# A change to a kernel

A Trainium2 kernel in raw Bass. Each change is traced through the code before it is run; then its result is given, and at the end why.

## The inputs

From the reference program:

~~~python
D_MODEL = 1024
BATCH = 1
SEQ = 256
DEPTH = 2
CHUNK = 64
N_A = DEPTH // 2
N_B = DEPTH - N_A
RET_HEADS = 4
RET_DK = D_MODEL // RET_HEADS
RET_DV = 2 * RET_DK
RET_V = RET_HEADS * RET_DV
MLA_HEADS = 8
QK_NOPE = 128
QK_ROPE = 64
V_HEAD = 128
Q_LORA = 256
KV_LORA = 128
Q_BLOCK = 128
N_EXPERTS = 16
N_GROUPS = 4
EXPERTS_PER_GROUP = N_EXPERTS // N_GROUPS
TOP_K = 2
D_EXPERT = 512
ROPE_THETA = 10000.0
EPS = 1e-6
kernel_name = "yoco_retention_mla_grouped_moe"
_drawn_inputs = setup_inputs
def setup_inputs(seed: int = 0) -> dict:
    key = jax.random.key(seed)
    ks = jax.random.split(key, 32)
    f32 = jnp.float32
    D = D_MODEL
    def nrm(k, shape, fan_in, mult=1.0):
        return jax.random.normal(k, shape, f32) * (mult * fan_in ** -0.5)
    def gain(k, shape):
        return 1.0 + 0.02 * jax.random.normal(k, shape, f32)
    offset = jax.random.randint(ks[2], (BATCH, 1), 0, 4096, dtype=jnp.int32)
    positions = offset + jnp.arange(SEQ, dtype=jnp.int32)[None, :]
    return {
        "x": jax.random.normal(ks[0], (BATCH, SEQ, D), f32),
        "c": jax.random.normal(ks[1], (BATCH, D), f32),
        "positions": positions,
        "w_mod": nrm(ks[3], (DEPTH, D, 6 * D), D, 0.5),
        "b_mod": 0.02 * jax.random.normal(ks[4], (DEPTH, 6 * D), f32),
        "norm_mix": gain(ks[5], (DEPTH, D)),
        "norm_ffn": gain(ks[6], (DEPTH, D)),
        "ret_w_in": nrm(ks[7], (N_A, D, 2 * D + 2 * RET_V), D),
        "ret_w_out": nrm(ks[8], (N_A, RET_V, D), RET_V),
        "w_mod_kv": nrm(ks[9], (D, 2 * D), D, 0.5),
        "b_mod_kv": 0.02 * jax.random.normal(ks[10], (2 * D,), f32),
        "norm_kv": gain(ks[11], (D,)),
        "mla_w_kv_a": nrm(ks[12], (D, KV_LORA + QK_ROPE), D),
        "mla_kv_norm": gain(ks[13], (KV_LORA,)),
        "mla_w_kv_b": nrm(ks[14], (KV_LORA, MLA_HEADS * (QK_NOPE + V_HEAD)), KV_LORA),
        "mla_w_q_a": nrm(ks[15], (N_B, D, Q_LORA), D),
        "mla_q_norm": gain(ks[16], (N_B, Q_LORA)),
        "mla_w_q_b": nrm(ks[17], (N_B, Q_LORA, MLA_HEADS * (QK_NOPE + QK_ROPE)), Q_LORA),
        "mla_w_o": nrm(ks[18], (N_B, MLA_HEADS * V_HEAD, D), MLA_HEADS * V_HEAD),
        "router_w": nrm(ks[19], (D, N_EXPERTS), D),
        "router_b": 0.01 * jax.random.normal(ks[20], (N_EXPERTS,), f32),
        "moe_w_gate": nrm(ks[21], (DEPTH, N_EXPERTS, D, D_EXPERT), D),
        "moe_w_up": nrm(ks[22], (DEPTH, N_EXPERTS, D, D_EXPERT), D),
        "moe_w_down": nrm(ks[23], (DEPTH, N_EXPERTS, D_EXPERT, D), D_EXPERT),
        "final_norm": gain(ks[24], (D,)),
    }
def setup_inputs(seed=0):
    import zlib
    import numpy as np
    out = dict(_drawn_inputs(seed))
    spreads = {}
    factors = {'b_mod_kv': 4.69,
     'norm_kv': 8.0,
     'mla_kv_norm': 8.0,
     'mla_q_norm': 8.0,
     'final_norm': 2.86}
    for name, (base, spread) in spreads.items():
        noise = np.random.default_rng([zlib.crc32(name.encode()), seed]).standard_normal(out[name].shape)
        drawn = base * np.exp(spread * noise) if base else spread * noise
        out[name] = __import__('jax').numpy.asarray(drawn.astype(out[name].dtype))
    for name, factor in factors.items():
        out[name] = (out[name] * factor).astype(out[name].dtype)
    return out
~~~

## The kernel

This version passes the check below. Parts that the changes do not touch are left out, as marked.

~~~python
from contextlib import ExitStack
import numpy as np
import concourse.bass as bass
from concourse import mybir
F32 = mybir.dt.float32
I32 = mybir.dt.int32
ALU = mybir.AluOpType
ACT = mybir.ActivationFunctionType
AX = mybir.AxisListType
P = 128
D = 1024
KT = D // P
# ... lines 13 to 16 left out
MH, NOPE, ROPE, VH = 8, 128, 64, 128
HALF = ROPE // 2
QL, KVL = 256, 128
NE, NG, EG = 16, 4, 4
DE = 512
PAIRS = NE // 2
SLOTS = 64
ROUNDS = SEQ // SLOTS
CH = 64
SOFT = float(NOPE + ROPE) ** -0.5
RING = 6
C_IDENT = 0
C_TRI = C_IDENT + P
C_ONES = C_TRI + P
# ... lines 31 to 33 left out
C_ROW = C_SUM4 + NE
# ... lines 35 to 40 left out
C_ALL = C_DECAY + RH * SEQ
# ... lines 42 to 64 left out
MODV = [(0, 0), (0, 1), (0, 2), (0, 3), (0, 4), (0, 5), (2, 0), (2, 1)] + [(1, i) for i in range(6)]
FIRST_MOD = 4
# ... lines 67 to 74 stand in the diff
        FOLDED[(_v, _half)] = len(FOLDED) + 1
MOD_STORED = {}
for _v, _w in enumerate(MODV):
# ... lines 78 to 89 stand in the diff
    ROUND_MODS.append(list(range(_m, _m + MODS_PER_ROUND[_r])))
    _m += len(ROUND_MODS[-1])
    if _r >= EARLY:
        STREAM.append(("win", _r))
    if _r > EARLY:
# ... lines 95 to 111 stand in the diff
            return ctx.enter_context(nc.sbuf_tensor(name, shape, dt))
        def sem(name):
            return ctx.enter_context(nc.semaphore(name))
# ... lines 115 to 119 left out
        gate = sb("gate", [P, 4, D])
        part = sb("part", [P, 2, D])
        cst = sb("cst", [P, C_ALL])
        rows, late = acc[0:N_ROWS, 0, :], acc[0:N_LATE, 1, :]
        gains = sb("gains", [3, P])
        cols = sb("cols", [P, KT, N_ROWS])
        cols_n = sb("cols_n", [P, KT, N_ROWS])
        gcol = sb("gcol", [P, KT, N_LATE])
        gcol_n = sb("gcol_n", [P, KT, N_LATE])
        ffn_n = sb("ffn_n", [P, 2, 2, KT])
        ffn_scale = sb("ffn_scale", [P, KT])
        wrm = sb("wrm", [P, KT, 32])
        shifted = sb("shifted", [P, NE])
        fixed = sb("fixed", [P, NE])
        logit = sb("logit", [P, TT, NE])
        eps = sb("eps", [P, 1])
        lat_gain = sb("lat_gain", [P, 3])
# ... lines 137 to 142 stand in the diff
        msq, var, root, rstd = stat[:, 0:4], stat[:, 4:8], stat[:, 8:12], stat[:, 12:16]
# ... lines 144 to 147 left out
        cmp1 = sb("cmp1", [P, TT * NG * EG * EG])
# ... lines 149 to 159 left out
        row_id = sb("row_id", [P, 1], I32)
# ... lines 161 to 169 left out
        at = [0]
# ... lines 171 to 184 left out
        prod = take(1024).rearrange("p (f s) -> p f s", f=2)
        at[0] = spare
# ... lines 187 to 193 stand in the diff
        def yT(k):
# ... lines 195 to 198 left out
        at[0] = kept
# ... lines 200 to 209 left out
        at[0] = kept
        hnT = take(2048).rearrange("p (k s) -> p k s", s=SEQ)
        oT = hnT
# ... lines 213 to 227 left out
        bank = [ctx.enter_context(nc.psum_tensor(f"bank{i}", [P, 512], F32)) for i in range(8)]
        mla_bank = bank[4:] + bank[:4]
        att_bank = [mla_bank[7], mla_bank[0], mla_bank[5]]
        ident = cst[:, C_IDENT:C_IDENT + P]
        tri = cst[:, C_TRI:C_TRI + P]
        ones = cst[:, C_ONES:C_ONES + P]
        slots0 = cst[:, C_SLOT:C_SLOT + SLOTS]
        outs = [nc.dram_tensor(f"outs{l}", (2 * SEQ, D), F32, kind="Internal").ap() for l in range(2)]
        def tok(tt):
            return slice(tt * P, (tt + 1) * P)
# ... lines 238 to 241 left out
        landed = [[sem(f"landed{f}_{i}") for i in range(RING)] for f in range(2)]
# ... lines 243 to 245 left out
        x_in = [sem(f"x_in{i}") for i in range(TT)]
        small_in, pos_in, cst_in, decay_in, gb_in, fn_in, router_in = (
            sem(n) for n in ("small_in", "pos_in", "cst_in", "decay_in", "gb_in", "fn_in", "router_in"))
        raw_dve, raw_act = sem("raw_dve"), sem("raw_act")
        rows_turned, cols_copied, c_silu = (sem(n) for n in ("rows_turned", "cols_copied", "c_silu"))
        angles_ready, trig_ready = sem("angles_ready"), sem("trig_ready")
# ... lines 252 to 259 stand in the diff
            sem(n) for n in ("win_done", "rope_mult", "rope_done", "v_copied", "g_silu"))
        ret_scores, inner_ready, o_done, o_var, o_root, o_norm, yh_ready, yh_turned, yT_copied = (
            sem(n) for n in ("ret_scores", "inner_ready", "o_done", "o_var", "o_root", "o_norm",
                             "yh_ready", "yh_turned", "yT_copied"))
        mix_done, h_prod, h_ready = sem("mix_done"), sem("h_prod"), sem("h_ready")
        h_turned, ht_act, ht_dve, prep_ready, fixed_done, fixed_copied = (
# ... lines 266 to 277 left out
        kv_done, kv_act, kv_dve, qb_done, qb_act, qb_dve, kr_mult, kr_ready, qr_mult, qr_ready = (
            sem(n) for n in ("kv_done", "kv_act", "kv_dve", "qb_done", "qb_act", "qb_dve", "kr_mult",
                             "kr_ready", "qr_mult", "qr_ready"))
# ... lines 281 to 287 left out
        S = {n: sem(n) for n in MOE}
# ... lines 289 to 293 left out
            def step(self, eng, ins):
                self.n += 1
                ins.then_inc(self.s, 1)
                eng.wait_ge(self.s, self.n)
        block = ctx.enter_context(nc.Block())
        @block.sync
        def _(sp):
            def source(kind, n):
                if kind == "mod":
                    m, b = MODV[n // 2]
                    w = t["w_mod_kv"] if m == 2 else t["w_mod"][m]
                    if n < FIRST_MOD:
                        c = (1 - n % 2) * D + (n // 2) * 512
                        return w[:, c:c + 512].rearrange("(p k) n -> p k n", p=P)
                    return w[:, b * D:(b + 1) * D].rearrange("(p k) n -> p k n", p=P)[:, 4 * (n % 2):4 * (n % 2) + 4, :]
                if kind == "win":
                    b = WIN[n]
                    return t["ret_w_in"][0, :, b * 512:(b + 1) * 512].rearrange("(k p) n -> p k n", p=P)
                if kind == "wout":
                    return t["ret_w_out"][0, n * 512:(n + 1) * 512, :].rearrange("(p k) n -> p k n", p=P)
                if kind == "kva":
                    return t["mla_w_kv_a"].rearrange("(p k) n -> p k n", p=P)
                if kind == "qa":
                    return t["mla_w_q_a"][0].rearrange("(p k) n -> p k n", p=P)
                if kind == "kvb":
                    return t["mla_w_kv_b"].rearrange("(k p) n -> p k n", p=P)
                if kind == "qb":
                    return t["mla_w_q_b"][0].rearrange("(k p) n -> p k n", p=P)
                n = int(kind[2])
                return t["mla_w_o"][0, n * 512:(n + 1) * 512, :].rearrange("(k p) n -> p k n", p=P)
            def load(i, src, halves=(0, 1)):
                if len(src.shape) == 4:
                    dst = slot(i).rearrange("p (a k n) -> p a k n", a=2, k=2)
                    for f in halves:
                        sp.dma_start(dst[:, f], src[:, f]).then_inc(landed[f][i % RING], 16)
                    return
                k, n = src.shape[1], src.shape[2]
                dst = slot(i)[:, 0:k * n].rearrange("p (k n) -> p k n", k=k)
                for f in halves:
                    ks, ns = slice(0, k), slice(f * n // 2, (f + 1) * n // 2)
                    if k > 1:
                        ks, ns = slice(f * k // 2, (f + 1) * k // 2), slice(0, n)
                    sp.dma_start(dst[:, ks, ns], src[:, ks, ns]).then_inc(landed[f][i % RING], 16)
            def matrix(l, pair, j):
                w = t[("moe_w_gate", "moe_w_up", "moe_w_down")[j // 2]][l]
                w = w[bass.ds(pair * 2 + j % 2, 1)]
                if j < 4:
# ... lines 341 to 347 stand in the diff
                if (kind, n) == ("wout", 3):
                    s, v = mix_done, 4
                sp.wait_ge(s, v)
# ... lines 351 to 370 left out
            for l in range(2):
# ... lines 372 to 400 left out
                def freed(j, begun):
                    if j == 0:
                        sp.wait_ge(S["gate_done"], begun)
                    if j == 2:
                        sp.wait_ge(S["up_done"], begun * 2)
                    if j == 4:
                        sp.wait_ge(S["down_done"], begun * 2)
# ... lines 408 to 438 left out
                for f in range(2):
                    for j in range(4, 6):
                        load(base + 14 + j, matrix(l, 3, j), (f,))
                with sp.Fori(4, PAIRS) as pair:
                    begun = sp.value_load(bounds[l][0:1, bass.ds(pair, 1)], min_val=1, max_val=ROUNDS * PAIRS * (l + 1))
# ... lines 444 to 452 stand in the diff
            sp.wait_ge(stored, 16 * TT)
        @block.tensor
        def _(pe):
# ... lines 456 to 459 left out
            def keep_warm(n, b):
                for _ in range(n):
                    pe.matmul(bank[b][:], ones, cst[:, 0:512], start=True, stop=True)
# ... lines 463 to 494 left out
            def mod_fold(m):
                pe.wait_ge(mod_sum, m + 1)
                v, f = divmod(m, 2)
                for j in range(4):
# ... lines 499 to 524 stand in the diff
                for k in range(KT):
# ... lines 526 to 572 left out
            for r in range(EARLY, 12):
# ... lines 574 to 598 left out
                if r >= 4 and r % 2 == 0:
# ... lines 600 to 609 left out
                                        start=(f == 0), stop=(f == 1))
# ... lines 611 to 616 stand in the diff
                    pe.wait_ge(g_silu, 2 * hd + 2)
# ... lines 618 to 623 left out
            def wout(i, tt):
# ... lines 625 to 638 left out
            pe.wait_ge(o_norm, 8)
# ... lines 640 to 664 stand in the diff
                pe.matmul(b[:, 0:NE], ones, shifted[:], start=True, stop=True).then_inc(fixed_done, 1)
            fixed_logits(0, bank[4])
            def experts(l):
                n = 1 + 2 * l
                def turn_h(tt, f):
                    for j in range(4):
                        k = 4 * f + j
                        at = bank[(5, 6, 7, 4)[2 * tt + f]][:, j * P:(j + 1) * P]
                        if tt == 1 and f == 1 and j >= 2:
                            at = bank[6][:, (j - 2) * P:(j - 1) * P]
# ... lines 675 to 700 left out
                for tt in range(TT):
# ... lines 702 to 708 stand in the diff
                ins.then_inc(counted, 1)
                pe.matmul(bank[4][:, 0:TT * NE], tri, chosen[:].rearrange("p t e -> p (t e)"), start=True, stop=False)
                pe.matmul(bank[4][:, NE:2 * NE], ones, chosen[:, 0, :], start=False, stop=True).then_inc(ranked, 1)
                keep_warm(1, 5)
# ... lines 713 to 718 stand in the diff
                    chosen_slots = pick_last if last else pick
                    with pe.Fori(begin, end) as u:
                        pe.wait_ge(S["picked"], u + pair + (PAIRS - 1) * l + (0 if last else 1))
# ... lines 722 to 840 left out
            def item(name, k):
# ... lines 842 to 844 left out
            kva = item("kva", 0)[:, 0:KT * 192].rearrange("p (k n) -> p k n", k=KT)
            pe.wait_ge(xn_dve, 8)
            pe.wait_ge(xn_act, 8)
            for tt in range(TT):
                for k in range(KT):
# ... lines 850 to 856 stand in the diff
                    ins = pe.matmul(mla_bank[5][:, f * SEQ:(f + 1) * SEQ], kr_w[:, f, k, :], hnT[:, k, :],
                                    start=(k == 0), stop=(k == KT - 1))
            ins.then_inc(kr_raw, 1)
            qa = item("qa", 0)[:, 0:KT * QL].rearrange("p (k n) -> p k n", k=KT)
            pe.wait_ge(xn_dve, 12)
            pe.wait_ge(xn_act, 12)
            for tt in range(TT):
                for k in range(KT):
# ... lines 865 to 872 stand in the diff
            pe.wait_ge(lat_norm, 4)
            for j in range(2):
                for tt in range(TT):
                    ins = pe.transpose(mla_bank[0][:, (2 * j + tt) * P:(2 * j + tt + 1) * P], qn[:, tt, j * P:(j + 1) * P], ident)
            ins.then_inc(lat_turned, 1)
# ... lines 878 to 883 stand in the diff
            pe.wait_ge(kr_mult, 2)
# ... lines 885 to 890 left out
            qb = item("qb", 0)[:, 0:2 * 1536].rearrange("p (k h n) -> p k h n", k=2, h=MH)
# ... lines 892 to 931 left out
            def attend(hd):
# ... lines 933 to 937 left out
# ... lines 938 to 943 stand in the diff
# ... lines 944 to 955 left out
            for i in range(2):
                w = item(f"wo{i}", 0).rearrange("p (k n) -> p k n", k=4)
# ... lines 958 to 970 stand in the diff
            A = act.activation
            act.dma_start(cst[:, 0:C_DECAY], t["constants"][:, 0:C_DECAY]).then_inc(cst_in, 16)
            act.dma_start(rows[13:15, :], t["norm_mix"]).then_inc(small_in, 16)
            act.dma_start(posi, t["positions"].to_broadcast([P, SEQ])).then_inc(pos_in, 16)
# ... lines 975 to 999 left out
            def modulate(n, dst, which, shift):
                for b in (1, 3):
                    act.wait_ge(y_turned, 2 * n + b + 1)
                    for f in range(2):
                        k = 2 * b + f
                        A(dst[:, k, :], bank[4 + b][:, f * SEQ:(f + 1) * SEQ], ACT.Identity,
                          bias=modc[:, shift + k:shift + k + 1],
# ... lines 1007 to 1009 left out
            A(cpad[:, :, 0], cols[:, :, 0], ACT.Silu).then_inc(c_silu, 1)
            squares_of(0)
            def copy_head(hd, g):
                act.wait_ge(yh_turned, 2 * hd + g + 1)
# ... lines 1014 to 1019 stand in the diff
# ... lines 1020 to 1032 left out
            for r in range(12):
# ... lines 1034 to 1050 left out
                    copy_head(hd - 1, 1)
# ... lines 1052 to 1061 stand in the diff
                    act.wait_ge(rt_sq, 3 * l + sq)
                    A(root[:, tt:tt + 1], msq[:, sq - 1:sq], ACT.Sqrt, bias=bias, scale=1.0 / D).then_inc(rt_root, 1)
                def copy_turned(b, q):
                    act.wait_ge(h_turned, 4 * l + q + 1)
                    A(xnT[:, 4 * (q % 2):4 * (q % 2) + 4, tok(q // 2)], bank[b][:].rearrange("p (k s) -> p k s", k=4), ACT.Copy).then_inc(ht_act, 1)
# ... lines 1067 to 1075 stand in the diff
                copy_turned(6, 1)
                act.wait_ge(h_ready, 4 * l + 4)
                A(y[:, 1, 512:1024], h[:, 1, 512:1024], ACT.Square, accum_out=msq[:, 2:3]).then_inc(rt_sq, 1)
# ... lines 1079 to 1113 left out
            act.dma_start(gate[:, 0, :], t["final_norm"].unsqueeze(0).to_broadcast([P, D])).then_inc(fn_in, 16)
# ... lines 1115 to 1122 stand in the diff
            for tt in range(TT):
                act.wait_ge(qa_raw, 1)
                A(qn[:, tt, :], mla_bank[6][:, tt * QL:(tt + 1) * QL], ACT.Square, accum_out=msq[:, 2 + tt:3 + tt]).then_inc(lat_sq, 1)
            act.wait_ge(lat_ms, 2)
            A(root[:, 0:4], var[:, 0:4], ACT.Sqrt).then_inc(lat_root, 1)
# ... lines 1128 to 1152 left out
            def head_out(hd):
                act.wait_ge(att_o, hd + 1)
                A(oT[:, hd, :], mla_bank[3 + hd % 2][:, 0:SEQ], ACT.Copy).then_inc(oT_ready, 1)
            head_exp(0)
            for hd in range(MH):
                if hd + 1 < MH:
                    head_exp(hd + 1)
                head_turned(hd)
# ... lines 1161 to 1166 stand in the diff
        def _(dve):
# ... lines 1168 to 1204 left out
            def scales(which, scol, gain):
                scale_steps.step(dve, dve.scalar_tensor_tensor(scale[:, which, :], modc[:, scol:scol + 8], 1.0,
                                                               gain, ALU.add, ALU.mult))
# ... lines 1208 to 1245 left out
            dve.wait_ge(angles_ready, 1)
# ... lines 1247 to 1262 stand in the diff
                    else:
# ... lines 1264 to 1278 stand in the diff
                    if MODV[v - 1] in GATES:
                        gate_store(v - 1, 1)
                elif MODV[v] in GATES:
                    gate_store(v, 0)
# ... lines 1283 to 1300 left out
            for r in range(12):
# ... lines 1302 to 1324 left out
                if r >= 4 and r % 2 == 1:
# ... lines 1326 to 1337 left out
                    for tt in range(TT):
# ... lines 1339 to 1374 stand in the diff
                    s = slice(n * 512, (n + 1) * 512)
                    dve.wait_ge(mix_done, 4 * l + i + 1)
                    dve.tensor_tensor(acc[:, tt, s], bank[banks[i]][:], gate[:, 2 * l, s], ALU.mult).then_inc(h_prod, 1)
                for i in range(3):
                    weighted(i)
                dve.wait_ge(rt_root, 2 * l + 1)
                dve.reciprocal(rstd[:, 0:1], root[:, 0:1]).then_inc(rstd_ready, 1)
                dve.wait_ge(rt_sq, 3 * l + 2)
                dve.tensor_scalar(msq[:, 3:4], msq[:, 1:2], 1.0 / D, EPS, ALU.mult, ALU.add).then_inc(rstd_ready, 1)
                weighted(3)
                dve.wait_ge(h_prod, 4 * l + 4)
                s = slice(512, 1024)
                dve.tensor_tensor(h[:, 1, s], h[:, 1, s], acc[:, 1, s], ALU.add).then_inc(h_ready, 1)
            def experts(l):
# ... lines 1389 to 1450 left out
                dve.tensor_tensor(pick.rearrange("p t (e s) -> p t e s", e=2), slots0.unsqueeze(1).unsqueeze(1).to_broadcast(four),
                                  place[:, :, 0:2].unsqueeze(3).to_broadcast(four), ALU.is_equal).then_inc(S["picked"], 1)
# ... lines 1453 to 1456 left out
                own.step(dve, dve.scalar_tensor_tensor(two_last[:, 1], rank_last, 0.5, chosen_last, ALU.is_gt, ALU.mult))
# ... lines 1458 to 1463 stand in the diff
                    dve.sem_inc(S["h_added"], 1)
# ... lines 1465 to 1502 left out
                if l == 0:
                    own.step(dve, dve.tensor_copy(boundf[:, 0:1], boundf[:, PAIRS:PAIRS + 1]))
# ... lines 1505 to 1518 stand in the diff
            dve.wait_ge(lat_root, 1)
            own.step(dve, dve.reciprocal(rstd[:, 0:4], root[:, 0:4]))
            for tt in range(TT):
                dve.tensor_scalar(cn[:, tt, :], mla_bank[4][:, tt * KVL:(tt + 1) * KVL], rstd[:, tt:tt + 1], None, ALU.mult).then_inc(lat_norm, 1)
            for tt in range(TT):
                dve.tensor_scalar(qn[:, tt, :], mla_bank[6][:, tt * QL:(tt + 1) * QL], rstd[:, 2 + tt:3 + tt], None, ALU.mult).then_inc(lat_norm, 1)
# ... lines 1525 to 1536 stand in the diff
                for i in range(2):
# ... lines 1538 to 1543 stand in the diff
            def head_max(hd):
# ... lines 1545 to 1564 left out
            for hd in range(MH):
# ... lines 1566 to 1572 stand in the diff
                inverse_rms(4, tt)
                dve.scalar_tensor_tensor(acc[:, tt, :], h[:, tt, :], rstd[:, tt:tt + 1], gate[:, 0, :],
                                         ALU.mult, ALU.mult).then_inc(h_ready, 1)
        @block.gpsimd
        def _(pool):
# ... lines 1578 to 1597 left out
            def experts(l):
# ... lines 1599 to 1607 left out
                def scatter(src, ids, landed):
                    pool.indirect_dma_start(out=outs[l], out_offset=bass.IndirectOffsetOnAxis(ap=ids, axis=0), in_=src,
                                            in_offset=None, bounds_check=2 * SEQ - 1, oob_is_err=False, engine_sem=S["issued"]).then_inc(landed, 16)
# ... lines 1611 to 1674 left out
                with pool.Fori(bound(slice(PAIRS - 1, PAIRS), PAIRS - 1), bound(slice(PAIRS, PAIRS + 1), PAIRS)) as u:
                    hold(S["info_done"], u + 2)
                    pick_of(pick_last, slot_last[:], place[:, :, NE - 2:NE]).then_inc(S["picked"], 1)
                    hold(S["picked"], (PAIRS - 1) * l + PAIRS - 1 + u + 1)
                    pool.tensor_scalar(slot_last[:], slot_last[:], float(SLOTS), None, ALU.add).then_inc(S["slots_ready"], 1)
                    hold(S["slots_ready"], PAIRS * l + PAIRS - 1 + u + 1)
                    pool.sem_inc(S["row_ready"], 1)
                    scatter(part[:, 0, :], row_id[:, 0:1], S["scattered"])
                    hold(S["scattered"], u * 16 + 16 * (l + 2))
                pool.sem_inc(S["slots_ready"], 1)
            into_h(0)
            router_rows(0)
            experts(0)
            kva = slot(MLA_AT)[:, 0:KT * 192].rearrange("p (k n) -> p k n", k=KT)
            for f in range(2):
                pool.wait_ge(landed[f][MLA_AT % RING], 16 * (MLA_AT // RING + 1))
            for f in range(2):
                src = kva[:, :, KVL + f * HALF:KVL + (f + 1) * HALF]
# ... lines 1693 to 1729 left out
~~~

## The check

Each version is built for the chip and then run in the instruction-level simulator with its race detector on. The run must end, and the outputs must be finite and agree with the reference within bounds. A version can fail by a data race, a semaphore race, a deadlock, NaN or inf, wrong values, a read of memory that it has not written, or a refusal by the build. The simulator fills memory that was never written with NaN and refuses most reads of bytes that still belong to an earlier tile.

## Change 1, to the kernel above

~~~diff
--- before.py
+++ after.py
@@ -67,8 +67,9 @@
 N_MOD = 2 * len(MODV)
 MOD_COL = {0: 0, 1: 48, 2: 96}
 GATES = {(0, 2): 0, (0, 5): 1, (1, 2): 2, (1, 5): 3}
-ROWV = [v for v in MODV[FIRST_MOD // 2:] if v not in GATES]
-VECS = [(0, 3), (2, 0), (1, 0), (1, 3)]
+ROW_PAIRS = [(3, 4), (6, 7), (8, 9), (11, 12)]
+ROW_OF = {v: (g, r) for g, pair in enumerate(ROW_PAIRS) for r, v in enumerate(pair)}
+LATE_MOD = 20
 FOLDED = {}
 for _v, _w in enumerate(MODV):
     for _half in range(2 if _w in GATES or 2 * _v < FIRST_MOD else 1):
@@ -78,12 +79,11 @@
     for _half in range(2 if _w in GATES or 2 * _v < FIRST_MOD else 0):
         MOD_STORED[(_v, _half)] = len(MOD_STORED) + 1
 FOLDED_ALL = [max(n for (w, _), n in FOLDED.items() if w == v) for v in range(len(MODV))]
-LAST_ROW = max(v for v in range(len(MODV)) if MODV[v] not in GATES)
 N_ROWS, N_LATE = 15, 5
 WIN = [0, 2, 1, 3] + [b for h in range(RH) for b in (4 + h, 8 + h)]
 EARLY = 3
 STREAM = [("mod", 0), ("mod", 1), ("win", 0), ("win", 1), ("win", 2), ("mod", 2), ("mod", 3)]
-MODS_PER_ROUND = (0, 0, 1, 3, 2, 2, 2, 2, 2, 2, 2, 2)
+MODS_PER_ROUND = (0, 0, 0, 1, 2, 2, 2, 2, 2, 2, 2, 1)
 ROUND_MODS = []
 _m = FIRST_MOD
 for _r in range(12):
@@ -95,17 +95,17 @@
         STREAM += [("mod", m) for m in ROUND_MODS[-1]]
     elif _r == EARLY:
         STREAM += [("mod", m) for m in range(FIRST_MOD, _m)]
-LAST_MODS = list(range(_m, N_MOD))
-STREAM += [("wout", i) for i in range(3)] + [("mod", m) for m in LAST_MODS[:3]] + [("wout", 3)]
-STREAM += [("mod", m) for m in LAST_MODS[3:]]
+assert _m == LATE_MOD
+STREAM += [("wout", i) for i in range(4)]
 N_RET = len(STREAM)
 OUTSIDE = 4
 ARENA = 11520
-MOE_AT = [N_RET, N_RET + 6 * PAIRS - OUTSIDE + 6]
 MLA_AT = N_RET + 6 * PAIRS - OUTSIDE
-MLA_ITEMS = ["kva", "qa", "kvb", "qb", "wo0", "wo1"]
+MLA_ITEMS = [("kva", 0), ("qa", 0), ("kvb", 0), ("qb", 0)] + [("mod", m) for m in range(LATE_MOD, LATE_MOD + 6)]
+MLA_ITEMS += [("wo0", 0), ("wo1", 0)] + [("mod", m) for m in range(LATE_MOD + 6, N_MOD)]
+MOE_AT = [N_RET, MLA_AT + len(MLA_ITEMS)]
 AT = {item: i for i, item in enumerate(STREAM)}
-AT.update({(name, 0): MLA_AT + i for i, name in enumerate(MLA_ITEMS)})
+AT.update({item: MLA_AT + i for i, item in enumerate(MLA_ITEMS)})
 def build_kernel(nc, t, out):
     with ExitStack() as ctx:
         def sb(name, shape, dt=F32):
@@ -137,6 +137,8 @@
         cpad = sb("cpad", [P, KT, 32])
         modc = sb("modc", [P, 112])
         scale = sb("scale", [P, 5, KT])
+        turned = sb("turned", [P, len(ROW_PAIRS), 2, KT])
+        row_late = sb("row_late", [64, 512])
         wr = sb("wr", [P, KT, 32])
         br = sb("br", [P, NE])
         stat = sb("stat", [P, 32])
@@ -187,7 +189,7 @@
         qT = take(2048).rearrange("p (k s) -> p k s", s=SEQ)
         kT = take(2048).rearrange("p (k s) -> p k s", s=SEQ)
         vh = take(2048).rearrange("p (b t n) -> p b t n", b=2, t=TT)
-        modrow = prod[0:64, 0, :]
+        row_tile = [prod[0:64, 0, :], prod[0:64, 1, :], prod[0:64, 0, :], row_late[:]]
         on, sg = acc[:, :, 0:512], acc[:, :, 512:1024]
         yTs = [y[:].rearrange("p t d -> p (t d)").rearrange("p (k s) -> p k s", s=SEQ),
                yT_late]
@@ -252,8 +254,8 @@
         dstep = sem("dstep")
         squares, meansq, roots, y_ready = (sem(n) for n in ("squares", "meansq", "roots", "y_ready"))
         y_turned, xn_dve, xn_act = sem("y_turned"), sem("xn_dve"), sem("xn_act")
-        scales_ready, rows_copied, vecs_turned, vecs_ready = (
-            sem(n) for n in ("scales_ready", "rows_copied", "vecs_turned", "vecs_ready"))
+        scales_ready, rows_copied, vecs_turned, vecs_ready, vecs_in, ffn_added = (
+            sem(n) for n in ("scales_ready", "rows_copied", "vecs_turned", "vecs_ready", "vecs_in", "ffn_added"))
         mod_step, mod_sum, mod_folded, mod_stored = (
             sem(n) for n in ("mod_step", "mod_sum", "mod_folded", "mod_stored"))
         win_done, rope_mult, rope_done, v_copied, g_silu = (
@@ -341,7 +343,7 @@
                     return w.rearrange("e (p k) n -> p (e k) n", p=P)
                 return w.rearrange("e (a p k) n -> p (e a) k n", p=P, a=2)
             def released(i):
-                kind, n = STREAM[i] if i < N_RET else (MLA_ITEMS[i - MLA_AT], 0)
+                kind, n = STREAM[i] if i < N_RET else MLA_ITEMS[i - MLA_AT]
                 s, v = {"mod": (mod_sum, n + 1), "win": (win_done, 2 * n + 2), "wout": (wo_used, n + 1),
                         "kva": (kr_raw, 1), "qa": (qa_raw, 1), "kvb": (kv_done, 8), "qb": (qb_done, 6),
                         "wo0": (wo_used, 4), "wo1": (mix_done, 8)}[kind]
@@ -444,9 +446,12 @@
                     reload(base + 14, pair, begun)
                 if l == 0:
                     total = sp.value_load(bounds[l][0:1, PAIRS:PAIRS + 1], min_val=PAIRS, max_val=ROUNDS * PAIRS * (l + 1))
-                    for j, kind in enumerate(MLA_ITEMS):
-                        freed(j, total)
-                        load(MLA_AT + j, source(kind, 0))
+                    for j, (kind, n) in enumerate(MLA_ITEMS):
+                        if j < RING:
+                            freed(j, total)
+                        else:
+                            released(MLA_AT + j - RING)
+                        load(MLA_AT + j, source(kind, n))
             for tt in range(TT):
                 sp.wait_ge(h_ready, 8 + tt + 1)
                 sp.dma_start(out[0, tok(tt), :], acc[:, tt, :]).then_inc(stored, 16)
@@ -499,26 +504,38 @@
                     o = bank[(6, 6, 4, 5)[m]][:, 4 * f + j:4 * f + j + 1]
                     ins = pe.matmul(o, part[:, v, f * 512 + j * P:f * 512 + (j + 1) * P], ones[:, 0:1], start=True, stop=True)
                 ins.then_inc(mod_folded, 1)
-            def gate_sum(v, n):
-                if v > FIRST_MOD // 2 or n:
+            def gate_sum(v, n, b=None):
+                if b is None and (v > FIRST_MOD // 2 or n):
                     pe.wait_ge(mod_stored, MOD_STORED[(v, n)] - 1)
-                pe.matmul(bank[5][:], ones, part[:, v % 2, n * 512:(n + 1) * 512], start=True, stop=True).then_inc(mod_folded, 1)
+                b = bank[5] if b is None else b
+                pe.matmul(b[:], ones, part[:, v % 2, n * 512:(n + 1) * 512], start=True, stop=True).then_inc(mod_folded, 1)
+            def row_sum(v, b):
+                pe.wait_ge(mod_sum, 2 * v + 2)
+                at = C_ROW + P - 1 - ROW_OF[v][1]
+                for g in range(2):
+                    ins = pe.matmul(b[32 * g:32 * g + 32, :], cst[:, at:at + 32], part[:, v % 2, g * 512:(g + 1) * 512],
+                                    start=(ROW_OF[v][1] == 0), stop=(ROW_OF[v][1] == 1))
+                ins.then_inc(mod_folded, 1)
             def mod_gather(m):
                 v, half = divmod(m, 2)
                 if half == 0:
                     if MODV[v - 1] in GATES and 2 * (v - 1) >= FIRST_MOD:
                         gate_sum(v - 1, 1)
                     return
-                pe.wait_ge(mod_sum, m + 1)
                 if MODV[v] in GATES:
+                    pe.wait_ge(mod_sum, m + 1)
                     gate_sum(v, 0)
                     return
-                row = ROWV.index(MODV[v])
-                at = C_ROW + P - 1 - row
-                for g in range(2):
-                    ins = pe.matmul(bank[4][32 * g:32 * g + 32, :], cst[:, at:at + 32], part[:, v % 2, g * 512:(g + 1) * 512],
-                                    start=(row == 0), stop=(v == LAST_ROW))
-                ins.then_inc(mod_folded, 1)
+                g, r = ROW_OF[v]
+                if g and r == 0:
+                    pe.wait_ge(rows_copied, g)
+                row_sum(v, bank[4])
+            def turn_ffn(g, b):
+                pe.wait_ge(rows_copied, g + 1)
+                for k in range(KT):
+                    ins = pe.matmul(b[:, 2 * k:2 * k + 2], row_tile[g][:, (k % 4) * P:(k % 4 + 1) * P],
+                                    ident[0:64, 32 * (k // 4):32 * (k // 4) + 2], start=True, stop=True)
+                ins.then_inc(vecs_turned, 1)
             keep_warm(3, 7)
             for tt in range(TT):
                 pe.wait_ge(y_ready, tt + 1)
@@ -611,6 +628,9 @@
                     ins.then_inc(ret_scores, 1)
                 for m in ROUND_MODS[r]:
                     mod_gather(m)
+                if r == 9:
+                    pe.wait_ge(mod_stored, MOD_STORED[(5, 1)])
+                    turn_ffn(0, bank[5])
                 if r >= 4 and r % 2 == 0 and hd:
                     turn_head(hd - 1, 1)
                 if r >= 4 and r % 2 == 1:
@@ -640,25 +660,10 @@
             wout(0, 1).then_inc(wo_used, 1)
             turn_head(3, 1)
             wout(1, 1).then_inc(wo_used, 1)
-            mod_gather(LAST_MODS[0])
             wout(2, 0)
-            mod_gather(LAST_MODS[1])
             wout(2, 1).then_inc(wo_used, 1)
-            mod_gather(LAST_MODS[2])
             pe.wait_ge(yT_copied, 8)
             wout(3, 0)
-            for m in LAST_MODS[3:]:
-                mod_gather(m)
-            pe.wait_ge(rows_copied, 1)
-            for k in range(KT):
-                for g in range(2):
-                    ins = pe.matmul(bank[6][64 * g:64 * g + 64, 8 * k:8 * k + 8], modrow[:, k::KT],
-                                    ident[0:64, 32 * g:32 * g + 8], start=True, stop=True)
-            for k in range(KT):
-                ins = pe.matmul(bank[6][:, 64 + 8 * k:72 + 8 * k], modrow[:, (k % 4) * P:(k % 4 + 1) * P],
-                                ident[0:64, 32 * (k // 4):32 * (k // 4) + 8], start=True, stop=True)
-            ins.then_inc(vecs_turned, 1)
-            gate_sum(len(MODV) - 1, 1)
             wout(3, 1)
             def fixed_logits(l, b):
                 pe.wait_ge(prep_ready, l + 1)
@@ -702,7 +707,12 @@
                     ins = pe.matmul(bank[6][:, tt * NE:(tt + 1) * NE], parts[:, tok(tt)],
                                     cst[:, C_SUM4:C_SUM4 + NE], start=True, stop=True)
                 ins.then_inc(logits, 1)
-                keep_warm(2, 7)
+                if l == 0:
+                    keep_warm(2, 7)
+                else:
+                    pe.wait_ge(mod_sum, N_MOD)
+                    gate_sum(13, 0, bank[1])
+                    gate_sum(13, 1, bank[2])
                 pe.wait_ge(chosen_ready, l + 1)
                 for tt in range(TT):
                     ins = pe.matmul(bank[7][:, 0:NE], ones, chosen[:, tt, :], start=(tt == 0), stop=(tt == 1))
@@ -713,6 +723,8 @@
                 pe.wait_ge(y_ready, 2 * n + 2)
                 pe.wait_ge(bounds_ready, l + 1)
                 pe.wait_ge(table_ready, l + 1)
+                if l:
+                    pe.wait_ge(mod_stored, MOD_STORED[(13, 1)])
                 if l == 0:
                     pe.sem_inc(S["info_done"], 1)
                 def rounds(pair, begin, end, here, w, last=False):
@@ -850,7 +862,6 @@
                     ins = pe.matmul(mla_bank[4][:, tt * KVL:(tt + 1) * KVL], hnT[:, k, tok(tt)], kva[:, k, 0:KVL],
                                     start=(k == 0), stop=(k == KT - 1))
             ins.then_inc(ck_raw, 1)
-            fixed_logits(1, mla_bank[7])
             for f in range(2):
                 pe.wait_ge(rope_w, f + 1)
                 for k in range(KT):
@@ -865,8 +876,11 @@
                     ins = pe.matmul(mla_bank[6][:, tt * QL:(tt + 1) * QL], xnT[:, k, tok(tt)], qa[:, k, :],
                                     start=(k == 0), stop=(k == KT - 1))
             ins.then_inc(qa_raw, 1)
+            pe.wait_ge(mod_sum, LATE_MOD + 2)
+            pe.wait_ge(kr_mult, 2)
+            gate_sum(10, 0, mla_bank[5])
+            gate_sum(10, 1, mla_bank[3])
             pe.wait_ge(lat_norm, 2)
-            pe.wait_ge(fixed_copied, 2)
             for tt in range(TT):
                 ins = pe.transpose(mla_bank[7][:, tok(tt)], cn[:, tt, :], ident)
             ins.then_inc(lat_turned, 1)
@@ -878,6 +892,8 @@
             kvb = item("kvb", 0)[:, 0:2048].rearrange("p (h n) -> p h n", h=MH)
             pe.wait_ge(ckT_ready, 1)
             for b in range(4):
+                if b == 2:
+                    pe.wait_ge(mod_stored, MOD_STORED[(10, 1)])
                 for j in range(2):
                     ins = pe.matmul(mla_bank[1 + b][:, j * SEQ:(j + 1) * SEQ], kvb[:, 2 * b + j, 0:NOPE], ckT, start=True, stop=True)
                 ins.then_inc(kv_done, 1)
@@ -938,6 +954,8 @@
                 pe.matmul(b[:, 0:P], v[:, 0, :], probT[:, hd % 2, 0:P], start=True, stop=True)
                 pe.matmul(b[:, P:SEQ], v[:, 0, :], probT[:, hd % 2, P:SEQ], start=True, stop=False)
                 pe.matmul(b[:, P:SEQ], v[:, 1, :], probT[:, hd % 2, SEQ:SEQ + P], start=False, stop=True).then_inc(att_o, 1)
+            pe.wait_ge(qr_mult, 4)
+            row_sum(11, mla_bank[6])
             pe.wait_ge(qb_act, 2)
             pe.wait_ge(qb_dve, 2)
             pe.wait_ge(qr_ready, 2)
@@ -958,13 +976,19 @@
                 for tt in range(TT):
                     for n in range(2):
                         for kk in range(4):
-                            ins = pe.matmul(mla_bank[(5, 6, 7, 0)[2 * tt + n]][:], oT[:, 4 * i + kk, tok(tt)],
+                            ins = pe.matmul(mla_bank[(5, 7, 0, 4)[2 * tt + n]][:], oT[:, 4 * i + kk, tok(tt)],
                                             w[:, kk, n * 512:(n + 1) * 512],
                                             start=(i == 0 and kk == 0), stop=(i == 1 and kk == 3))
                         if i == 1:
                             ins.then_inc(mix_done, 1)
                         elif tt == 1 and n == 1:
                             ins.then_inc(wo_used, 1)
+                        if (i, tt, n) == (0, 1, 0):
+                            row_sum(12, mla_bank[6])
+                        if (i, tt, n) == (1, 0, 0):
+                            turn_ffn(3, mla_bank[2])
+                        if (i, tt, n) == (1, 1, 0):
+                            fixed_logits(1, mla_bank[3])
             experts(1)
         @block.scalar
         def _(act):
@@ -1014,6 +1038,17 @@
                 k = 4 * hd + 2 * g
                 A(yTs[k // 8][:, k % 8:k % 8 + 2, :], bank[7][:].rearrange("p (k s) -> p k s", k=2),
                   ACT.Copy).then_inc(yT_copied, 1)
+            def copy_rows(g, b):
+                act.wait_ge(mod_folded, FOLDED_ALL[ROW_PAIRS[g][1]])
+                if g == 2:
+                    act.wait_ge(vecs_in, 64)
+                    act.wait_ge(vecs_turned, 1)
+                A(row_tile[g], b[0:64, :], ACT.Copy).then_inc(rows_copied, 1)
+                act.wait_ge(rows_copied, g + 1)
+                if g:
+                    act.wait_ge(vecs_in, 32 * g)
+                for r in range(2):
+                    act.dma_start(turned[:, g, r, :], row_tile[g][r:64:32, :].rearrange("g (p k) -> g p k", k=KT)).then_inc(vecs_in, 16)
             def modulate_half(f):
                 act.wait_ge(scales_ready, f + 1)
                 act.wait_ge(mod_stored, 2 * f + 2)
@@ -1052,10 +1087,11 @@
                 if r >= 4 and r % 2 == 1:
                     act.wait_ge(o_var, hd + 1)
                     A(root[:, 0:2], var[:, 0:2], ACT.Sqrt).then_inc(o_root, 1)
+                if r in (7, 9):
+                    copy_rows(0 if r == 7 else 1, bank[4])
             copy_head(3, 0)
             copy_head(3, 1)
-            act.wait_ge(mod_folded, FOLDED_ALL[LAST_ROW])
-            A(modrow, bank[4][0:64, :], ACT.Copy).then_inc(rows_copied, 1)
+            copy_rows(2, bank[4])
             def experts(l):
                 n = 1 + 2 * l
                 def root_of(tt, sq, bias):
@@ -1067,9 +1103,8 @@
                 act.wait_ge(h_ready, 4 * l + 2)
                 A(y[:, 0, :], h[:, 0, :], ACT.Square, accum_out=msq[:, 0:1]).then_inc(rt_sq, 1)
                 root_of(0, 1, eps[:])
-                if l == 0:
-                    act.wait_ge(fixed_done, 1)
-                    A(fixed[:], bank[4][:, 0:NE], ACT.Copy).then_inc(fixed_copied, 1)
+                act.wait_ge(fixed_done, l + 1)
+                A(fixed[:], bank[(4, 7)[l]][:, 0:NE], ACT.Copy).then_inc(fixed_copied, 1)
                 act.wait_ge(h_ready, 4 * l + 3)
                 A(y[:, 1, 0:512], h[:, 1, 0:512], ACT.Square, accum_out=msq[:, 1:2]).then_inc(rt_sq, 1)
                 copy_turned(5, 0)
@@ -1115,8 +1150,6 @@
             squares_of(2)
             modulate(2, hnT, 4, MOD_COL[2])
             modulate(2, xnT, 2, MOD_COL[1])
-            act.wait_ge(fixed_done, 2)
-            A(fixed[:], mla_bank[7][:, 0:NE], ACT.Copy).then_inc(fixed_copied, 1)
             for tt in range(TT):
                 act.wait_ge(ck_raw, 1)
                 A(cn[:, tt, :], mla_bank[4][:, tt * KVL:(tt + 1) * KVL], ACT.Square, accum_out=msq[:, tt:tt + 1]).then_inc(lat_sq, 1)
@@ -1161,6 +1194,7 @@
                 if hd:
                     head_out(hd - 1)
             head_out(MH - 1)
+            copy_rows(3, mla_bank[6])
             experts(1)
             squares_of(4)
         @block.vector
@@ -1247,16 +1281,17 @@
             own.step(dve, dve.scalar_tensor_tensor(crem, rem, -1.0, rem, ALU.mult, ALU.max))
             dve.tensor_scalar(crem, crem, -1.0, float(np.pi / 2), ALU.mult, ALU.add).then_inc(angles_ready, 1)
             steps = Count(mod_step)
-            def mod_main(m):
+            def mod_main(m, ks=(0, 1, 2, 3)):
                 v, half = divmod(m, 2)
                 i = AT[("mod", m)]
                 w = slot(i).rearrange("p (k n) -> p k n", k=4)
                 o = part[:, v % 2, :]
-                for f in range(2):
-                    dve.wait_ge(landed[f][i % RING], 16 * (i // RING + 1))
-                if half == 0:
-                    dve.wait_ge(mod_folded, FOLDED_ALL[v - 2])
-                for k in range(4):
+                if ks[0] == 0:
+                    for f in range(2):
+                        dve.wait_ge(landed[f][i % RING], 16 * (i // RING + 1))
+                    if half == 0:
+                        dve.wait_ge(mod_folded, FOLDED_ALL[v - 2])
+                for k in ks:
                     c = cpad[:, 4 * half + k, 0:1]
                     if half == 0 and k == 0:
                         ins = dve.tensor_scalar(o, w[:, k, :], c, None, ALU.mult)
@@ -1264,15 +1299,35 @@
                         ins = dve.scalar_tensor_tensor(o, w[:, k, :], c, o, ALU.mult, ALU.add)
                     if half == 0 or k < 3:
                         steps.step(dve, ins)
+                if ks[-1] < 3:
+                    return
                 if half == 0:
                     dve.sem_inc(mod_sum, 1)
                 else:
                     ins.then_inc(mod_sum, 1)
-            def gate_store(v, n):
+            def gate_store(v, n, b=None):
                 dve.wait_ge(mod_folded, FOLDED[(v, n)])
                 dve.wait_ge(gb_in, 16 * 4)
                 o = gate[:, GATES[MODV[v]], n * 512:(n + 1) * 512]
-                dve.tensor_tensor(o, bank[5][:], o, ALU.add).then_inc(mod_stored, 1)
+                b = bank[5] if b is None else b
+                dve.tensor_tensor(o, b[:], o, ALU.add).then_inc(mod_stored, 1)
+            def vectors(g, bias):
+                c = (MOD_COL[0] + 3 * KT, MOD_COL[2], MOD_COL[1], MOD_COL[1] + 3 * KT)[g]
+                dve.wait_ge(vecs_in, 32 * (g + 1))
+                dve.tensor_tensor(modc[:, c:c + 16].rearrange("p (r k) -> p r k", r=2), turned[:, g], bias.rearrange("p k v -> p v k"),
+                                  ALU.add).then_inc(vecs_ready, 1)
+                dve.wait_ge(vecs_ready, g + 1)
+            def ffn_vectors(l, b):
+                dve.wait_ge(vecs_turned, l + 1)
+                own.step(dve, dve.tensor_tensor(ffn_n[:, l], b[:, 0:16].rearrange("p (k r) -> p r k", r=2),
+                                                cols_n[:, :, 4 + 6 * l:6 + 6 * l].rearrange("p k v -> p v k"), ALU.add))
+            def router_prep(l):
+                own.step(dve, dve.scalar_tensor_tensor(ffn_scale[:], ffn_n[:, l, 1], 1.0, gcol_n[:, :, 2 + l], ALU.add, ALU.mult))
+                dve.wait_ge(router_in, 32)
+                own.step(dve, dve.tensor_tensor(wrm[:], wr[:], ffn_scale[:].unsqueeze(2).to_broadcast([P, KT, 32]), ALU.mult))
+                moved = cmp1[:, 0:KT * NE].rearrange("p (k e) -> p k e", e=NE)
+                own.step(dve, dve.tensor_tensor(moved, wr[:, :, 0:NE], ffn_n[:, l, 0].unsqueeze(2).to_broadcast([P, KT, NE]), ALU.mult))
+                dve.tensor_reduce(shifted[:], moved.rearrange("p k e -> p e k"), AX.X, ALU.add).then_inc(prep_ready, 1)
             def mod_store(m):
                 v, half = divmod(m, 2)
                 if half == 0:
@@ -1339,36 +1394,14 @@
                         dve.wait_ge(o_norm, 2 * hd + tt + 1)
                         dve.wait_ge(g_silu, 2 * hd + tt + 1)
                         dve.tensor_tensor(on[:, tt, :], on[:, tt, :], sg[:, tt, :], ALU.mult).then_inc(yh_ready, 1)
-            for i, m in enumerate(LAST_MODS):
-                mod_main(m)
-                if i:
-                    mod_store(m - 1)
-            mod_store(LAST_MODS[-1])
-            dve.wait_ge(vecs_turned, 1)
-            for w, b in VECS:
-                c = MOD_COL[w] + KT * b
-                n = ROWV.index((w, b))
-                src = bank[6][:, 0:64].rearrange("p (k r) -> p r k", k=KT)[:, n:n + 2]
-                bias = (gcol[:, :, 0:2] if w == 2 else cols[:, :, 1 + 6 * w + b:3 + 6 * w + b]).rearrange("p k v -> p v k")
-                dve.tensor_tensor(modc[:, c:c + 16].rearrange("p (r k) -> p r k", r=2), src, bias, ALU.add).then_inc(vecs_ready, 1)
-            dve.wait_ge(vecs_ready, 4)
+            vectors(0, cols[:, :, 4:6])
             scales(1, MOD_COL[0] + 32, gcol[:, :, 2])
+            ffn_vectors(0, bank[5])
+            router_prep(0)
+            vectors(1, gcol[:, :, 0:2])
+            scales(4, MOD_COL[2] + 8, gcol[:, :, 4])
+            vectors(2, cols[:, :, 7:9])
             scales(2, MOD_COL[1] + 8, cols[:, :, 14])
-            scales(3, MOD_COL[1] + 32, gcol[:, :, 3])
-            scales(4, MOD_COL[2] + 8, gcol[:, :, 4])
-            for w in range(2):
-                n = ROWV.index((w, 3))
-                src = bank[6][:, 64:128].rearrange("p (k r) -> p r k", k=KT)[:, n:n + 2]
-                own.step(dve, dve.tensor_tensor(ffn_n[:, w], src, cols_n[:, :, 4 + 6 * w:6 + 6 * w].rearrange("p k v -> p v k"), ALU.add))
-            def router_prep(l):
-                own.step(dve, dve.scalar_tensor_tensor(ffn_scale[:], ffn_n[:, l, 1], 1.0, gcol_n[:, :, 2 + l], ALU.add, ALU.mult))
-                dve.wait_ge(router_in, 32)
-                own.step(dve, dve.tensor_tensor(wrm[:], wr[:], ffn_scale[:].unsqueeze(2).to_broadcast([P, KT, 32]), ALU.mult))
-                moved = cmp1[:, 0:KT * NE].rearrange("p (k e) -> p k e", e=NE)
-                own.step(dve, dve.tensor_tensor(moved, wr[:, :, 0:NE], ffn_n[:, l, 0].unsqueeze(2).to_broadcast([P, KT, NE]), ALU.mult))
-                dve.tensor_reduce(shifted[:], moved.rearrange("p k e -> p e k"), AX.X, ALU.add).then_inc(prep_ready, 1)
-            router_prep(0)
-            gate_store(len(MODV) - 1, 1)
             def mixed(l, banks):
                 def weighted(i):
                     tt, n = i // 2, i % 2
@@ -1458,6 +1491,9 @@
                 own.step(dve, dve.tensor_reduce(in_last[:].rearrange("p t f -> p f t"), two_last, AX.X, ALU.add))
                 own.step(dve, dve.tensor_tensor(in_last[:], in_last[:], cst[:, C_BACK:C_BACK + 2 * TT].rearrange("p (t f) -> p t f", f=2), ALU.mult))
                 dve.tensor_scalar(back_id[:], in_last[:], float(NO_ROW), None, ALU.add).then_inc(back_ready, 1)
+                if l:
+                    gate_store(13, 0, bank[1])
+                    gate_store(13, 1, bank[2])
                 dve.wait_ge(bounds_ready, l + 1)
                 if l == 0:
                     dve.sem_inc(S["yg_ready"], 2)
@@ -1505,14 +1541,16 @@
             mixed(0, (0, 1, 2, 3))
             experts(0)
             normed(2)
-            router_prep(1)
             modulate(2, hnT, 4, MOD_COL[2])
             modulate(2, xnT, 2, MOD_COL[1])
+            mod_main(20)
+            mod_main(21)
             dve.wait_ge(kr_raw, 1)
             for i in range(2):
                 w = trig[:, 1, i:i + 1, :].to_broadcast([P, 2, SEQ])
                 dve.tensor_tensor(mprod[:, i, :].rearrange("p (f s) -> p f s", f=2),
                                   mla_bank[5][:].rearrange("p (f s) -> p f s", f=2), w, ALU.mult).then_inc(kr_mult, 1)
+            mod_main(22)
             dve.wait_ge(lat_sq, 4)
             dve.tensor_scalar(var[:, 0:2], msq[:, 0:2], 1.0 / KVL, EPS, ALU.mult, ALU.add).then_inc(lat_ms, 1)
             dve.tensor_scalar(var[:, 2:4], msq[:, 2:4], 1.0 / QL, EPS, ALU.mult, ALU.add).then_inc(lat_ms, 1)
@@ -1525,12 +1563,15 @@
             dve.wait_ge(lat_turned, 2)
             for j in range(2):
                 dve.tensor_scalar(qaT[:, j, :], mla_bank[0][:, j * SEQ:(j + 1) * SEQ], lat_gain[:, 1 + j:2 + j], None, ALU.mult).then_inc(qaT_ready, 1)
+            gate_store(10, 0, mla_bank[5])
+            gate_store(10, 1, mla_bank[3])
             for b in (2, 4):
                 dve.wait_ge(kv_done, b)
                 dve.tensor_copy(knT[:, 2 * (b - 1):2 * b, :], mla_bank[b][:].rearrange("p (k s) -> p k s", k=2)).then_inc(kv_dve, 1)
             for b in (1, 3):
                 dve.wait_ge(kv_done, 4 + b + 1)
                 dve.tensor_copy(vm[:, b // 2, 512:1024], mla_bank[(5, 6, 7, 0)[b]][:]).then_inc(kv_dve, 1)
+            mod_main(23, (0, 1))
             dve.wait_ge(kr_ready, 5)
             for f in range(2):
                 dve.wait_ge(qb_done, 1 + f)
@@ -1538,6 +1579,7 @@
                     w = trig[:, 1, i:i + 1, :].to_broadcast([P, 2, SEQ])
                     dve.tensor_tensor(mprod[:, 2 * f + i, :].rearrange("p (f s) -> p f s", f=2),
                                       mla_bank[5 + f][:].rearrange("p (f s) -> p f s", f=2), w, ALU.mult).then_inc(qr_mult, 1)
+            mod_main(23, (2, 3))
             for b in (2, 4):
                 dve.wait_ge(qb_done, 2 + b)
                 dve.tensor_copy(qnT[:, 2 * (b - 1):2 * b, :], mla_bank[b][:].rearrange("p (k s) -> p k s", k=2)).then_inc(qb_dve, 1)
@@ -1566,7 +1608,13 @@
                 head_scale(hd)
                 if hd + 2 < MH:
                     head_max(hd + 2)
-            mixed(1, (1, 2, 3, 4))
+            for m in range(24, N_MOD):
+                mod_main(m)
+            vectors(3, cols[:, :, 10:12])
+            scales(3, MOD_COL[1] + 32, gcol[:, :, 3])
+            ffn_vectors(1, mla_bank[2])
+            router_prep(1)
+            mixed(1, (1, 3, 4, 0))
             experts(1)
             dve.wait_ge(fn_in, 16)
             for tt in range(TT):
~~~

### Trace

Step 1. Hunks in order.
- Constants: `ROW_PAIRS`, `ROW_OF`, `LATE_MOD = 20`; `ROWV`, `VECS`, `LAST_ROW` gone.
- `MODS_PER_ROUND` shrinks; mods 20 to 27 move into `MLA_ITEMS`; `MOE_AT` and `AT` follow.
- New SBUF `turned` and `row_late`; `row_tile` holds two `prod` halves, the first again, then `row_late`.
- New semaphores `vecs_in`, `ffn_added`.
- SP: `released` and the MLA load loop.
- PE: `gate_sum(b)`, `row_sum`, `turn_ffn`; the round 9 turn; the wout tail loses its gathers, the `rows_copied` wait and the bank 6 turns.
- PE experts: for l=1, gate 13 goes to banks 1 and 2. MLA: gate 10 goes to mla 5 and 3, rows 11 and 12 to mla 6, output banks become (5,7,0,4), `fixed_logits(1)` goes to mla 3.
- ACT: `copy_rows` with DMAs; the `fixed` copy moves.
- DVE: `mod_main` in parts, `vectors`, `ffn_vectors`, new placement of `router_prep` and gate stores.

Step 2. Schedule counts. The rounds hold 1 + 7*2 + 1 = 16 mods, so `_m` = 4 + 16 = 20 and the assert holds. Round 3 has m=4, round 6 has 9 and 10, round 7 has 11 and 12, round 9 has 15 and 16, round 11 has 19. FOLDED: v4 is 8, v5 is 9 and 10, v7 is 12, v9 is 14, v10 is 15 and 16, v11 is 17, v12 is 18, v13 is 19 and 20. MOD_STORED: (5,1) is 8, (10,1) is 10, (13,1) is 12. PE issues the folds in that order.

Step 3. Ring. STREAM has 7 + 9 + 16 + 4 = 36 items, MLA_AT = 36 + 48 - 4 = 80, and MOE_AT[1] = 94. MLA_AT + j is congruent to base + 14 + j modulo 6 (80 and 50 both give 2), so `freed(j, total)` still names the right slot. For j=6 (mod 22), `released(80)` waits `kr_raw` 1. For j=8 it waits `kv_done` 8, for j=10 `mod_sum` 21, for j=13 `mod_sum` 24. Can SP and DVE wait in a circle? mod 23 needs only `qa_raw`, which PE reaches without it, and mod 27 needs mod 23. No cycle.

Step 4. Row layout. `r:64:32` takes partitions r and r+32, each split 64 by 8, so element g*512 + 8p + k reaches partition 64g+p, column k. The removed `modrow[:, k::KT]` turn gave the same mapping. Source shape [2,64,8] against destination [128,8] has equal counts; the Trainium skill does not say what the builder requires of those shapes. The source steps partitions in dim 0 only, which is legal.

Step 5. `vecs_in` carries two DMAs per group. Could a partial sum of two groups meet a wait? Group g issues only after `act.wait_ge(vecs_in, 32 * g)`, so at a threshold every earlier DMA has fully landed. The copy into `row_tile[2]`, which reuses `row_tile[0]`, waits `vecs_in` 64 and `vecs_turned` 1, covering both readers. Whether `prod` is otherwise free from round 7 on depends on omitted allocation lines.

Step 6. Bank 4 users in time order.
- `row_sum(3)` and `row_sum(4)` write it; ACT `copy_rows(0, bank[4])` reads it at the end of round 7, making `rows_copied` 1.
- `row_sum(6)` in round 8 is preceded by `pe.wait_ge(rows_copied, g)` with g=1. ACT reads again after round 9, making 2.
- `row_sum(8)` in round 10 waits 2, and `row_sum(9)` in round 11 makes `mod_folded` 14. ACT reads with `copy_rows(2, bank[4])`, making 3.
- Next writer: `fixed_logits(0, bank[4])`, whose matmul writes columns 0 to 15 of bank 4.

What makes PE wait for that third read? The removed tail had `pe.wait_ge(rows_copied, 1)` before `fixed_logits`. The new tail is `wout(2, 1)`, `pe.wait_ge(yT_copied, 8)`, `wout(3, 0)`, `wout(3, 1)`, then `pe.wait_ge(prep_ready, l + 1)`. `yT_copied` 8 comes from `copy_head(3, 1)`, which ACT issues before `copy_rows(2, bank[4])`, so it proves nothing about the later copy.

Step 7. Could `prep_ready` 1 carry the order? DVE runs `vectors(0, ...)` with `vecs_in` 32, `scales(1)`, `ffn_vectors(0)` with `vecs_turned` 1, and `router_prep(0)` with `router_in` 32. All of that can finish from group 0 alone. `vectors(2)`, the first to need `vecs_in` 96 and hence `rows_copied` 3, stands after `router_prep(0)`. Formerly `router_prep(0)` followed `vecs_turned`, which PE raised after `rows_copied`.

Step 8. Could `wout(3, .)` carry it through its weight load? Item 35 waits for item 29, mod 18, so `mod_sum` 19, raised by DVE. That says nothing of ACT's copy. The body of `wout` is partly left out, but its printed inputs, the ring and `yTs`, do not depend on `rows_copied`. PE may therefore write bank 4 while ACT reads partitions 0 to 63 of it. The PSUM page of the Trainium skill requires a semaphore by bank and quadrant between two engines. The two `wout` calls probably make the write later in time, but nothing orders it.

Step 9. Remaining banks. `turn_ffn(0, bank[5])` waits `mod_stored` 8, after the last read of bank 5. Gate 10: mla 5 is free by `kr_mult` 2, mla 3 (bank 7) by `xn_act` 12; reuse at b=2 waits `mod_stored` 10. mla 6 for rows 11 is free by `qr_mult` 4, and no printed attention line names mla 6. mla 4 in the output product was last read by `head_out(7)`; the loop reads `oT[:, 7]` with no wait on `oT_ready` inside it, so its wait lies in omitted lines before it.

Step 10. Layer 1. `fixed_logits(1, mla_bank[3])` is bank 7, and ACT reads `bank[(4,7)[l]]` after `fixed_done` 2. `turn_h(1, 0)` also writes bank 7, needing `h[:, 1, 0:512]`. The copy precedes ACT's Square that waits `h_ready` 4l+3, so `h_ready` itself does not show that the copy finished. PE's waits there are left out, and this stays open. Gate 13 in banks 1 and 2: bank 1 is mla 5, whose output `mixed(1, (1, 3, 4, 0))` reads before experts; rounds wait `mod_stored` 12.

Step 11. Deadlock for the tail: ACT's `copy_rows(3)` waits fold 18, PE issues `row_sum(12)` after `mod_sum` 26, and DVE's mod 26 waits `mod_folded` 18, mod 24 waits 16. Each is produced without the waiter.

Step 12. Weighing. Values, counts and ring releases trace cleanly. The met fault is the missing order between ACT's third read of bank 4 and PE's `fixed_logits(0, bank[4])`; it exists on every schedule as an unordered pair, and it comes before the layer 1 doubt, which is of the same kind. The forecast is that the race detector will report bank 4.

Verdict before the run: it fails with a data race (chance of passing: 23 in 100).

### Result

The version failed with a data race.

~~~text
PsumBankConflict: PSUM bank conflict (core 0): PE WRITE(bank4) and the earlier Activation READ(bank4) both use PSUM bank 4, partitions 0-31, and nothing orders them: the earlier instruction is Activation instruction #63 and engine PE is only synchronized with Activation instructions through #62.
Prior Instruction I-3232 : ACT Activation wait:S[vecs_turned]>=1 out=[dt.float32@arena_set+3456:[[11520, 64], [1, 512]]] in=[dt.float32@bank4_set:[[512, 64], [1, 512]], 0, 1, 0] func=ActivationFunctionType.Copy  update:S[rows_copied]++1
Current Instruction I-1159 :  PE Matmult wait:S[prep_ready]>=1 out=[dt.float32@bank4_set:[[512, 128], [1, 16]]] in=[dt.float32@shifted_set:[[16, 128], [1, 16]], dt.float32@cst_set+256:[[1770, 128], [1, 128]]] start_tensor_calc=True stop_tensor_calc=True tile_size=(128, 128) tile_position=(0, 0)  update:S[fixed_done]++1
~~~

## Trying a fix

Step 6 found it: Activation #63, raising `rows_copied` to 3, is `copy_rows(2, bank[4])`; PE's Matmult is `fixed_logits(0, bank[4])`, synchronized only through #62. PE must wait for 3. Step 10's layer 1 doubt likely repeats it in bank 7, so `turn_h(1, 0)` waits for `fixed_copied`.

~~~diff
--- before.py
+++ after.py
@@ -669,8 +669,11 @@
                 pe.wait_ge(prep_ready, l + 1)
                 pe.matmul(b[:, 0:NE], ones, shifted[:], start=True, stop=True).then_inc(fixed_done, 1)
+            pe.wait_ge(rows_copied, 3)
             fixed_logits(0, bank[4])
             def experts(l):
                 n = 1 + 2 * l
                 def turn_h(tt, f):
+                    if tt == 1 and f == 0:
+                        pe.wait_ge(fixed_copied, l + 1)
                     for j in range(4):
                         k = 4 * f + j
~~~

The third `rows_copied` increment completes ACT's bank 4 read before PE writes. It needs fold 14, `vecs_in` 64 and `vecs_turned` 1, all available without `fixed_logits`, so no circle forms. The `fixed_copied` wait follows the matmul that raises `fixed_done` to l + 1, and likewise closes none. The remaining risk is a second fault behind the first: the reuse of `prod`, the row DMA shapes, or a bank used in left-out attention lines. Chance of passing: 66 in 100.

The patched version failed with a data race.

~~~text
RaceCondition: Single-core race (core 0)
WRITE(part) without proper synchronization with prior op READ(part) that updates scattered to 144, but this WRITE only waited on scattered >= 128. The prior op is SDMA packets on SWDGE queue 0 (qPoolDynamic) engines 0,1,2,3,4,5,6,7,8,9,10,11,12,13,14,15 (#14 on engine 0).
Prior Instruction I-5134 :  PL DMACopy out=[dt.float32@outs0_set:[[1024, 512], [1, 1024]]] in=[dt.float32@part_set:[[2048, 128], [1, 1024]], dt.int32@row_id_set:[[1, 128], [1, 1]], R[Pool_val_511_5132]] queue=qPoolDynamic mode=Copy oob_is_err=False cce_op=AluOpType.bypass single_packet=False ant_dge_precooked=False  update:S[scattered]+=16 update:S[issued]++1
[cut]
~~~

### A second try, on top of the first

The bank 4 report is gone; another race now shows. Its cut message names Pool's DMACopy out of `part[:, 0, :]`, raising `scattered` to 144, and a write that knew only 128. The writer's name is cut off; it is likely DVE's `mod_main(20)`: v = 10, so it writes `part[:, 0, :]`, and `mod_main` waits for landed halves and `mod_folded`, never for Pool. Round u = 7 gives 7 * 16 + 32 = 144 in Pool's last hold; DVE's 128 likely dates from before that round's scatter. The change placed mods 20 to 27 in the buffer after `experts(0)`. The round total is read at run time, so no fixed `scattered` count serves. Pool's increment of the unused `ffn_added`, after its last hold, covers every scatter; DVE waits once before mod 20, which covers mods 21 to 27.

~~~diff
--- before.py
+++ after.py
@@ -1547,4 +1547,5 @@
             modulate(2, hnT, 4, MOD_COL[2])
             modulate(2, xnT, 2, MOD_COL[1])
+            dve.wait_ge(ffn_added, 1)
             mod_main(20)
             mod_main(21)
@@ -1737,4 +1738,5 @@
             router_rows(0)
             experts(0)
+            pool.sem_inc(ffn_added, 1)
             kva = slot(MLA_AT)[:, 0:KT * 192].rearrange("p (k n) -> p k n", k=KT)
             for f in range(2):
~~~

Pool's last hold waits for every scatter of layer 0, then `ffn_added` carries that to DVE before its first late write of `part`. Pool ends `experts(0)` without any late mod, and DVE's later `kr_raw` wait already depends on Pool through `rope_w`, so no circle forms. The risk is a left-out Pool line of layer 1 that touches `part` early, or another fault in the MLA banks that this race hid. Chance of passing: 66 in 100.

The patched version passed the check.

The run confirms both orders the messages asked for, in the simulator; the patched version was not run on a chip. It cures both faults and keeps the change. The second message is cut before it names the writer of `part`; that writer and the round u = 7 were inferred from the printed lines, and the run that passed fits them. The `fixed_copied` wait rests on left-out waits, and no run tested it alone. The missing order of mods 20 and 21 behind Pool's last scatter, which the wait supplies, was the race itself, since both mods write `part[:, 0, :]`.

## Why change 1 failed

For bank 4 the rule is the PSUM page's, in the Trainium skill: two engines on one bank and quadrant need a semaphore. Before the change one `pe.wait_ge(rows_copied, 1)` stood between the single row copy and `fixed_logits`. By that page an overlap on a chip raises `PSUM_COLLISION` and the reader mostly gets wrong data; a matmul that ran first would corrupt columns 0 to 15 of the copied rows. How often timing would bring them together is not run.

For `part` the rule is that a DMA's source may be overwritten by a compute engine only after the writer knows the DMA complete, here by its completion semaphore's full count, known to the writer directly or through an engine that waited for it. Before the change all 28 mods were done before `experts(0)`, so no mod wrote `part` after a scatter had read it. The late mods kept only their own waits, and those reach DVE's and PE's work and the weight loads. Pool had the needed wait at the end of its last loop, but nothing passed it on to DVE before mod 20.

The trace in hindsight. The forecast was right about bank 4. Step 6 found the pair by asking what makes PE wait for the third read, and step 7 closed the detour through `prep_ready`. No step followed the scatters out of `part`, so the trace missed the race that the first run hid.

Step 3 is false in "mod 23 needs only `qa_raw`": that frees the slot, but DVE reaches `mod_main(23, (0, 1))` only after waits up to `kv_done` 8. Step 11 is false in "mod 26 waits `mod_folded` 18": v is 13, so the wait is `FOLDED_ALL[11]`, 17. Neither adds a cycle.

Steps 5, 8, 9 and 10 leaned on left-out lines. The first message settles step 8. Step 10's doubt, bank 7 between the `fixed` copy and `turn_h`, was never reported; the patched version has a wait there, so its run does not show whether the left-out lines already ordered it.

To carry over. When a change removes a block of PE work, list the waits removed with it. For each later writer of a PSUM bank, check that some remaining semaphore is raised by the last reader itself or by something ordered after it, not by an instruction issued before it or by a chain that needs only an earlier group. When it moves work to a later phase, check every buffer the work writes against that phase's readers, DMAs included.
